# A change to a kernel

A Trainium2 kernel in raw Bass. Each change is traced through the code before it is run; then its result is given, and at the end why.

## The inputs

From the reference program:

~~~python
D_MODEL = 2048
BATCH = 1
SEQ = 256
DEPTH = 1
CHUNK = 64
Q_BLOCK = 128
HEAD_DIM = 128
D_MIX = D_MODEL
D_SB = D_MIX // 2
D_CH = D_MIX - D_SB
N_HEADS_SB = D_SB // HEAD_DIM
N_HEADS_CH = D_CH // HEAD_DIM
LEFT_CHUNKS = 8
BAND = LEFT_CHUNKS + 1
REL_CLIP = 256
N_REL = REL_CLIP + CHUNK
D_IN = 4 * D_SB + 4 * D_CH
NORM_EPS = 1e-6
NEG_BIG = -1e30
MLA_NOPE = 128
MLA_ROPE = 64
MLA_V = 128
MLA_HEADS = D_MODEL // MLA_V
MLA_Q_RANK = 768
MLA_KV_RANK = 512
MLA_QK = MLA_NOPE + MLA_ROPE
ROPE_THETA = 10000.0
SWA_HEAD_DIM = 64
SWA_HEADS = D_MODEL // SWA_HEAD_DIM
SWA_KV_HEADS = 4
SWA_GROUP = SWA_HEADS // SWA_KV_HEADS
WINDOW = 128
BLOCK = 128
REL_BUCKETS = 32
REL_MAX_DIST = 128
D_FF = 5632
CONV_WIDTH = 3
EPS = 1e-6
NEG = -1e30
MLA_IN = MLA_Q_RANK + MLA_KV_RANK + MLA_ROPE
SWA_Q = SWA_HEADS * SWA_HEAD_DIM
SWA_KV = SWA_KV_HEADS * SWA_HEAD_DIM
N_BRANCH = 2
IN_COLS = MLA_IN + SWA_Q + 2 * SWA_KV + N_BRANCH * D_MODEL
_drawn_inputs = setup_inputs
def setup_inputs(seed=0):
    out = dict(first_inputs(seed))
    for name, value in second_inputs(seed + 1).items():
        if name != "x":
            out[name + "_2"] = value
    return out
def setup_inputs(seed=0):
    import zlib
    import numpy as np
    out = dict(_drawn_inputs(seed))
    spreads = {}
    factors = {'norm_g': 6.122,
     'q_norm_g': 8.0,
     'k_norm_g': 8.0,
     'rel_bias': 8.0,
     'g_q_lat_2': 50.392,
     'g_kv_lat_2': 23.096,
     'sinks_2': 56.128,
     'conv_b_2': 200.0,
     'c_2': 3.509,
     'w_ada_2': 3.298,
     'b_ada_2': 8.0,
     'g_pre_mix_2': 8.0,
     'g_post_mix_2': 8.0,
     'w_in_2': 4.818,
     'w_uq_2': 5.144,
     'w_ukv_2': 4.839,
     'rel_bias_2': 44.38,
     'w_o_2': 4.82,
     'g_pre_ffn_2': 8.0,
     'g_post_ffn_2': 8.0,
     'w_up_2': 4.689,
     'conv_w_2': 4.679,
     'w_down_2': 4.686}
    for name, (base, spread) in spreads.items():
        noise = np.random.default_rng([zlib.crc32(name.encode()), seed]).standard_normal(out[name].shape)
        drawn = base * np.exp(spread * noise) if base else spread * noise
        out[name] = __import__('jax').numpy.asarray(drawn.astype(out[name].dtype))
    for name, factor in factors.items():
        out[name] = (out[name] * factor).astype(out[name].dtype)
    return out
~~~

## The kernel

This version passes the check below. Parts that the changes do not touch are left out, as marked.

~~~python
from contextlib import ExitStack, contextmanager
import numpy as np
import concourse.bass as bass
from concourse import mybir
F32 = mybir.dt.float32
F32R = mybir.dt.float32r
BF16 = mybir.dt.bfloat16
ALU = mybir.AluOpType
ACT = mybir.ActivationFunctionType
AX = mybir.AxisListType
ds = bass.ds
P = 128
SEQ = 256
ST = SEQ // P
D = 2048
KT = D // P
PANEL = 512
SLOTS = KT // 2
AHEAD = 3
RING = 4
EPS = 1e-6
NEG = -1e30
HD = 128
# ... lines 24 to 37 left out
C_ADA, C_CONVB, C_CONVW = 128, 256, 384
# ... lines 39 to 47 left out
        if self.i is not None and key in self.stride:
# ... lines 49 to 52 left out
    def ready(self, sem, k=1):
        return self._next(("ready", sem.name), k) + self.credits.get(sem.name, 0)
    def free(self, sem, k=1):
        return self._next(("free", sem.name), k)
    def skip(self, sem, k=1, what="ready"):
# ... lines 58 to 62 left out
            what, sem = name.split("_", 1)
            keys[(what, sem)] = k
        before = dict(self.count)
# ... lines 66 to 74 left out
def block_kernel(nc, x, norm_g, w_in, q_norm_g, k_norm_g, rel_bias, w_out, c_2, w_ada_2, b_ada_2,
# ... lines 76 to 79 left out
    with ctx:
        def sb(name, shape, dt=F32):
# ... lines 82 to 89 left out
        def sem(name):
            s = ctx.enter_context(nc.semaphore(name))
            semaphores[name] = s
            return s
        raw = sb("raw", [P, RING, 1024])
        w_hi = sb("w_hi", [P, RING, 1024], F32R)
        w_lo = sb("w_lo", [P, RING, 1024], F32R)
        aT = sb("aT", [P, KT, 2, SEQ], F32R)
        aT_hi, aT_lo = aT[:, :, 0, :], aT[:, :, 1, :]
# ... lines 99 to 102 left out
        def rows(at, width):
            return arena[:, at:at + ST * width].rearrange("p (s n) -> p s n", s=ST)
        X = rows(0, D)
# ... lines 106 to 117 left out
        MIX = rows(4096, D)
        G_MIX = arena[:, 8192:8192 + D]
        G_FFN = arena[:, 4096:4096 + D]
        H_FFN = rows(6144, D)
        YT = arena[:, 6144:6144 + FT * SEQ].rearrange("p (f t) -> p f t", f=FT)
        JUNK = arena[:, 10240:10240 + 8 * PANEL].rearrange("p (b n) -> p b n", b=8)
        B_MIX = arena[:, 4096:4096 + D]
        ADA_GT1 = arena[:, 6144:6144 + D]
        ADA_SH2 = [arena[:, at:at + D] for at in (14336, 10240)]
# ... lines 127 to 147 left out
        stat = sb("stat", [P, 16])
# ... lines 149 to 153 left out
        GATES = (rows(18432, PANEL), rows(12288, PANEL))
        squares = sb("squares", [P, 4 * ST])
# ... lines 156 to 158 left out
        PS = ctx.enter_context(nc.psum_tensor("PS", [P, 8, 512], F32))
        B_T, B_S0, B_S1, B_P, B_O = 2, 3, 4, 5, 7
# ... lines 161 to 173 left out
        landed = [sem(f"landed{i}") for i in range(RING)]
        hi_ready, lo_ready = sem("hi_ready"), sem("lo_ready")
        chunk_used = sem("chunk_used")
        acc_ready = sem("acc_ready")
        acc_free = [sem("acc_free0"), sem("acc_free1")]
# ... lines 179 to 185 left out
        x_again, rope_landed = sem("x_again"), sem("rope_landed")
# ... lines 187 to 194 left out
        act_step, dve_step, pool_step = sem("act_step"), sem("dve_step"), sem("pool_step")
        var_ready, std_ready = sem("var_ready"), sem("std_ready")
        x2_ready = sem("x2_ready")
# ... lines 198 to 211 left out
        kr_staged, kr_T, kr_ready = sem("kr_staged"), sem("kr_T"), sem("kr_ready")
        lat_inv = sem("lat_inv")
        acc_zeroed, row_landed, ffn_row_landed = sem("acc_zeroed"), sem("row_landed"), sem("ffn_row_landed")
        spread_done, g_read, g_copied = sem("spread_done"), sem("g_read"), sem("g_copied")
        conv_b, conv_sum = sem("conv_b"), sem("conv_sum")
        conv_a, conv_d, conv_s, y_done = sem("conv_a"), sem("conv_d"), sem("conv_s"), sem("y_done")
# ... lines 218 to 223 stand in the diff
        def part_of(buf, m, width):
            if width == PANEL:
                return buf[:, m % RING, :]
            return buf[:, m % RING, :].rearrange("p (k n) -> p k n", k=2)[:, :, 0:width]
        def lat_width(m):
            return LAT - 2 * PANEL if 2 * SLOTS <= m < 3 * SLOTS else PANEL
        block = ctx.enter_context(nc.Block())
        PE_PANEL = dict(ready_lo_ready=8, free_acc_free0=1, free_acc_free1=1)
        LANDED = {f"ready_landed{r}": 16 for r in range(RING)}
        ACT_PANEL = dict(**{k: 2 * v for k, v in LANDED.items()}, free_chunk_used=8)
        DVE_PANEL = dict(ready_hi_ready=8)
        START_B = (1, 3)
        X_PIECES = ((0, 256), (256, 512), (512, 1024), (1024, 1536), (1536, D))
        COLUMNS = ((0, 1), (2, 3), (4,), (5,), (6,), (7,), (), ())
        def due(slot, after, start, before):
            j, odd = divmod(slot - after, 2)
# ... lines 240 to 245 stand in the diff
            T = Tally(sp, credits)
            n_raw, n_ada, n_bias = [0], [0], [0]
            def load(src, first=False):
                m = n_raw[0]
                n_raw[0] += 1
                if not first:
                    sp.wait_ge(lo_ready, T.ready(lo_ready))
                dst = raw[:, m % RING, :]
# ... lines 254 to 256 left out
                sp.dma_start(dst, src).then_inc(landed[m % RING], 16)
            def load_chunk(w, j, c0, first=False, width=PANEL):
                load(w[2 * P * j:2 * P * (j + 1), ds(c0, width)].rearrange("(k p) n -> p k n", p=P), first)
            def load_ada(row, c0):
                j = n_ada[0] % 2
                n_ada[0] += 1
                sp.wait_ge(ada_done, T.free(ada_done))
                sp.dma_start(ada_raw[:, j, :], w_ada_2[0, ds(row, P), ds(c0, 1024)]).then_inc(ada_landed[j], 16)
            def panel(w, c0, following, beside=None, width=PANEL):
                for slot in range(SLOTS):
                    if slot + RING < SLOTS:
                        load_chunk(w, slot + RING, c0, width=width)
                    else:
                        following(slot + RING - SLOTS)
                    if beside is not None:
                        beside(slot)
# ... lines 273 to 284 left out
            for j, (a, b) in enumerate(X_PIECES):
                sp.dma_start(X[:, :, a:b], x[0, :, a:b].rearrange("(s p) n -> p s n", p=P)).then_inc(x_landed[j], 16)
# ... lines 287 to 314 left out
            def ada_piece(part, kt0):
                def beside(i, slot):
                    if slot % 2 == 0:
                        load_ada(i * (2 * P) + (kt0 + slot // 4) * P, part * D + 1024 * (slot // 2 % 2))
                return beside
# ... lines 320 to 367 left out
            with T.loop(KT, ready_lo_ready=8, free_ada_done=2) as i:
                up_panel(i + 1, i)
            with T.loop(4, ready_lo_ready=8) as i:
                up_panel(i + (KT + 1))
            up_panel(21, last=True)
            with T.loop(FT // 2 - 2, ready_lo_ready=4) as i:
                for j in range(2):
                    for half in range(2):
                        load_down(i * 2 + (2 + j), half)
            for half in range(2):
                for j in range(2):
# ... lines 379 to 385 stand in the diff
        def _(pool):
            T = Tally(pool, credits)
            def select(dst, keep_if, base, channel, step, fill):
                return nc.gpsimd.affine_select(out=dst, in_=dst, compare_op=keep_if, fill=fill, base=base,
                                               pattern=[[step, dst.shape[1]]], channel_multiplier=channel)
# ... lines 391 to 404 left out
            nc.gpsimd.nop().then_inc(const_ready, 1)
# ... lines 406 to 425 left out
            pool.wait_ge(acc_free[1], credits["acc_free1"] + 9)
# ... lines 427 to 466 left out
            pool.wait_ge(acc_free[1], credits["acc_free1"] + 16 + 4 + 4 + 6 + 1)
# ... lines 468 to 481 left out
            pool.wait_ge(acc_free[1], credits["acc_free1"] + 16 + 4 + 4 + 6 + 8 + 1)
# ... lines 483 to 500 left out
            nc.gpsimd.memset(ADA_SH2[1], 0.0).then_inc(acc_zeroed, 1)
            nc.gpsimd.dma_start(G_MIX, bass.AP(g_post_mix_2.tensor, 0, [[0, P], [1, D]])).then_inc(row_landed, 16)
            pool.wait_ge(x_saved, 32)
            pool.wait_ge(gates_used, credits["gates_used"] + 4 + 4 + 4)
            nc.gpsimd.dma_start(B_MIX, bass.AP(b_ada_2.tensor, GT1 * D, [[0, P], [1, D]])).then_inc(row_landed, 16)
            for s in range(ST):
                nc.gpsimd.dma_start(X[:, s, :], x1_dram[s * P:(s + 1) * P, :]).then_inc(x_again, 16)
            pool.wait_ge(rows_T, 8 + 8 + 8 + 5 + 8)
            nc.gpsimd.memset(ADA_GT2, 0.0).then_inc(acc_zeroed, 1)
            pool.wait_ge(acc_zeroed, 6)
# ... lines 511 to 516 stand in the diff
            n = [0]
            def split(width=PANEL):
                m = n[0]
                n[0] += 1
                act.wait_ge(landed[m % RING], T.ready(landed[m % RING], 16))
                act.wait_ge(chunk_used, T.free(chunk_used))
                nc.scalar.activation(part_of(w_hi, m, width), part_of(raw, m, width), ACT.Copy).then_inc(hi_ready, 1)
            for at, src in ((C_NORM, norm_g), (C_C, c_2)):
                act.dma_start(PARAM[at:at + KT, 0, :], src.rearrange("a (r n) -> (a r) n", n=P)).then_inc(norm_landed, 16)
            give(act, "qkT_full", "pT_full", "sb_qkT", "sb_w_done")
            nc.scalar.preload_act_table_set("natural_log_exp_and_others")
# ... lines 528 to 534 stand in the diff
                act.wait_ge(std_ready, T.ready(std_ready))
                r = stat[:, 8 + at:8 + at + n]
                nc.scalar.activation(r, stat[:, at:at + n], ACT.Ln).then_inc(act_step, 1)
                act.wait_ge(act_step, T.ready(act_step))
                nc.scalar.activation(r, r, ACT.Exp, scale=-0.5).then_inc(var_ready, 1)
            def columns_hi(j, dst, gain=None, shift=None, banks=B_T):
                act.wait_ge(rows_T, T.ready(rows_T))
                bank = PS[:, banks + j % 4, :]
                if gain is None:
                    last = nc.scalar.activation(dst[:, 2 * j:2 * j + 2, :], bank.rearrange("p (k t) -> p k t", k=2),
                                                ACT.Copy)
# ... lines 546 to 569 left out
            def after_S(kind, i=None, j=None):
# ... lines 571 to 575 left out
                for e in range(n):
# ... lines 577 to 579 left out
                    for t, (a, b) in enumerate(((0, P), (P, 384))):
                        last = nc.scalar.activation(s_sb[:, e, a:b], s_sb[:, e, a:b], ACT.Exp,
                                                    bias=smx[:, 4 + n * t + e:5 + n * t + e],
                                                    accum_out=smx[:, 8 + n * t + e:9 + n * t + e])
# ... lines 584 to 590 left out
            def squares_b(p):
                for s in range(ST):
                    act.wait_ge(acc_free[s], T.ready(acc_free[s]))
                    for j in range(PANEL // HD):
                        nc.scalar.activation(full[:, 0:HD], QKV_B[:, s, ds(p * PANEL + j * HD, HD)], ACT.Square,
                                             accum_out=mean_b[:, s, ds(p * (PANEL // HD) + j, 1)]).then_inc(act_step, 1)
# ... lines 597 to 626 left out
            def copy_out(dst, chunks=SLOTS, row_scale=None):
                for s in range(ST):
                    products(s, chunks)
                    d = dst(s)
                    nc.scalar.activation(d, PS[:, s, 0:d.shape[-1]], ACT.Copy,
                                         scale=row_scale(s) if row_scale else 1.0).then_inc(acc_free[s], 1)
            def gate(func, gates=GATES[1], row_scale=None):
# ... lines 634 to 636 left out
                for s in range(ST):
                    products(s)
                    nc.scalar.activation(gates[:, s, :], PS[:, s, :], func,
                                         scale=row_scale(s) if row_scale else 1.0).then_inc(acc_free[s], 1)
            SP_ = ACT_PANEL
            norm = (lambda k: col[:, C_NORM + k:C_NORM + k + 1], lambda k: zero_c[:])
            def x_square(s, half):
                for j in range(3 + 2 * half):
                    act.wait_ge(x_landed[j], 16)
                nc.scalar.activation(X_SQ, X[:, s, 1024 * half:1024 * (half + 1)], ACT.Square,
                                     accum_out=squares[:, 2 * s + half:2 * s + half + 1]).then_inc(act_step, 1)
# ... lines 648 to 658 left out
            for slot in range(SLOTS):
# ... lines 660 to 665 left out
                if slot == 5:
                    for s in range(ST):
                        x_square(s, 1)
                    act.nop().then_inc(var_ready, 1)
# ... lines 670 to 675 left out
            act.nop().then_inc(sums_b_ready, 1)
# ... lines 677 to 681 left out
            nc.scalar.activation(inv_b[:], inv_b[:], ACT.Exp, scale=-0.5).then_inc(inv_b_ready, 1)
# ... lines 683 to 699 left out
            T.skip(acc_ready, 2)
            T.skip(chunk_used, 2 * SLOTS)
# ... lines 702 to 704 left out
            def heads(slot, start, before):
                if h := due(slot, 3, start, before):
                    sb_C(h[2] % 2) if h[0] == "sb" else after_P(h[0])
                if (h := due(slot, 2, start, before)) and h[0] != "sb":
                    after_S(*h)
                if (h := due(slot, 1, start, before)) and h[0] == "sb":
# ... lines 711 to 726 stand in the diff
                for s in range(ST):
                    act.wait_ge(acc_free[s], T.ready(acc_free[s]))
                    square(X[:, s, ds(p * PANEL, PANEL)], squares[:, ds(p + 4 * s, 1)])
            first_panel(aT_hi)
            nc.scalar.preload_act_table_set("natural_log_exp_and_others")
            x1_squares(0)
# ... lines 733 to 736 left out
            act.nop().then_inc(var_ready, 1)
# ... lines 738 to 747 left out
            for slot in range(SLOTS):
                if slot == SLOTS - 1:
                    for s in range(ST):
                        products(s)
                        nc.scalar.activation(KR[:, s, :], PS[:, s, LAT - 2 * PANEL - ROPE:LAT - 2 * PANEL], ACT.Copy)
                        nc.scalar.activation(LATR[:, s, 2 * PANEL:LAT], PS[:, s, 0:LAT - 2 * PANEL], ACT.Copy)\
                            .then_inc(acc_free[s], 1)
# ... lines 755 to 762 left out
            nc.scalar.activation(krT[0:ROPE, :], PS[0:ROPE, B_O, 0:SEQ], ACT.Copy).then_inc(kr_ready, 1)
            act.wait_ge(x_saved, 32)
            for c in range(3):
                for k in range(QT - 1):
                    split()
                    if c == 0 and k < 4:
                        part, s = divmod(k, ST)
                        act.wait_ge(acc_free[s], 1 + 16 + 4 + 3)
                        square(LATR[:, s, 0:Q_RANK] if part == 0 else LATR[:, s, Q_RANK:Q_RANK + KV_RANK],
                               squares[:, k:k + 1])
                    if c == 0 and k == 3:
                        act.nop().then_inc(var_ready, 1)
# ... lines 775 to 777 left out
                for half in range(2):
                    for s in range(ST):
                        products(s if half else 0, QT)
                        nc.scalar.activation(Q[:, s, 1024 * c + PANEL * half:1024 * c + PANEL * (half + 1)],
                                             PS[:, 2 * half + s, :], ACT.Copy,
                                             scale=stat[:, 10 + s:11 + s]).then_inc(acc_free[s], 1)
# ... lines 784 to 793 left out
            panel(("mla", 0))
            with T.loop(3, **SP_, **HEADS4) as i:
                panel(("mla", i + 1), ("mla", i))
            T.skip(acc_ready, 4)
            T.skip(chunk_used, 4 * SLOTS)
            panel(("swa", 0), ("mla", 3), ACT.Sigmoid)
            with T.loop(3, **GATED, **HEADS4, ready_act_step=1, free_gates_used=1) as i:
                panel(("swa", i + 1), ("swa", i), ACT.Sigmoid)
# ... lines 802 to 809 stand in the diff
            def first_squares():
# ... lines 811 to 830 stand in the diff
                    act.wait_ge(chunk_used, T.ready(chunk_used, SLOTS))
                for k in parts:
                    last = nc.scalar.activation(halves[b][k], PS[:, bank + 2 * k, SEQ:2 * SEQ], ACT.Copy)
                last.then_inc(conv_b, 1)
            def taps(pair, b, summed=None):
                act.wait_ge(conv_sum, summed or T.ready(conv_sum))
                act.wait_ge(y_done, T.free(y_done))
                for k, (dst, tile) in enumerate(((conv_g[b], pair), (conv_u[b], pair + FT))):
                    last = nc.scalar.activation(dst, halves[b][k], ACT.Identity,
                                                bias=col[:, ds(tile + C_CONVB, 1)],
                                                scale=col[:, ds(tile + (C_CONVW + 2 * P), 1)])
                last.then_inc(conv_a, 1)
            def silu(b):
                act.wait_ge(conv_d, T.ready(conv_d))
                nc.scalar.activation(conv_g[b], conv_g[b], ACT.Silu).then_inc(conv_s, 1)
            def y_split(kt, slot):
                nc.scalar.activation(aT_hi[:, slot, :], YT[:, ds(kt, 1), :].rearrange("p a t -> p (a t)"),
                                     ACT.Copy).then_inc(y_hi, 1)
# ... lines 849 to 890 left out
            y_split(FT - 3, 1)
            split()
            split()
            y_split(FT - 2, 0)
            y_split(FT - 1, 3)
# ... lines 896 to 907 stand in the diff
            n = [0]
            def split(width=PANEL):
                m = n[0]
                n[0] += 1
                dve.wait_ge(hi_ready, T.ready(hi_ready))
                nc.vector.tensor_tensor(part_of(w_lo, m, width), part_of(raw, m, width),
                                        part_of(w_hi, m, width).bitcast(F32), ALU.subtract).then_inc(lo_ready, 1)
            def link(ins):
                ins.then_inc(dve_step, 1)
                dve.wait_ge(dve_step, T.ready(dve_step))
            give(dve, "acc_free0", "acc_free1", "ada_done", "s_read", "o_done", "bias_used", "conv_sum", "y_done", "gates_used",
                 "sb_o_done")
            def products(s, chunks=SLOTS):
                if s == 0:
                    dve.wait_ge(acc_ready, T.ready(acc_ready))
                else:
                    dve.wait_ge(chunk_used, T.ready(chunk_used, chunks))
            def gated(s, squares=False):
                if squares:
                    dve.wait_ge(gate_ready, T.ready(gate_ready))
                else:
                    dve.wait_ge(acc_free[s], T.ready(acc_free[s]))
# ... lines 930 to 933 left out
            def copy_out(dst, chunks=SLOTS):
                for s in range(ST):
                    products(s, chunks)
                    d = dst(s)
                    nc.vector.tensor_copy(d, PS[:, s, 0:d.shape[-1]]).then_inc(acc_free[s], 1)
            def scaled_out(dst):
                for s in range(ST):
                    products(s)
                    nc.vector.tensor_scalar(dst(s), PS[:, s, :], stat[:, 8 + s:9 + s], None, ALU.mult)\
                        .then_inc(acc_free[s], 1)
# ... lines 944 to 949 left out
            def ada(acc, half, kt):
# ... lines 951 to 955 left out
                nc.vector.scalar_tensor_tensor(out=part, in0=ada_raw[:, j, :], scalar=silu_c[:, ds(kt, 1)],
                                               in1=part, op0=ALU.mult, op1=ALU.add).then_inc(ada_done, 1)
# ... lines 958 to 964 left out
            def mod_sums(part, bank):
# ... lines 966 to 969 left out
                nc.vector.tensor_tensor(mod[:, part, :], total, col[:, C_ADA + KT * part:C_ADA + KT * (part + 1)],
                                        ALU.add).then_inc(mod_ready, 1)
                T.skip(mod_ready)
            def gain(j, g, part):
                dve.wait_ge(mod_ready, T.ready(mod_ready, 0))
                nc.vector.scalar_tensor_tensor(out=gains[:, j, :], in0=mod[:, part, :], scalar=1.0,
                                               in1=col[:, g:g + KT], op0=ALU.add, op1=ALU.mult).then_inc(mod_ready, 1)
                dve.wait_ge(mod_ready, T.ready(mod_ready))
            def mean(at, widths, parts=1):
                dve.wait_ge(var_ready, T.ready(var_ready))
                n = ST * len(widths)
                v = stat[:, at:at + n]
                link(nc.vector.tensor_reduce(v, squares[:, 0:n * parts].rearrange("p (s j) -> p s j", s=n), AX.X,
                                             ALU.add))
                for j, width in enumerate(widths):
                    last = nc.vector.tensor_scalar(v[:, ST * j:ST * (j + 1)], v[:, ST * j:ST * (j + 1)], 1.0 / width,
                                                   EPS, ALU.mult, ALU.add)
                last.then_inc(std_ready, 1)
            def newton(r, v, t):
# ... lines 989 to 994 stand in the diff
            def diagonals(at, n=ST):
                for j in range(n):
                    last = nc.vector.tensor_scalar(diag[:, j, :], ident[:], stat[:, 8 + at + j:9 + at + j], None,
                                                   ALU.mult)
                last.then_inc(rows_ready, 2)
            def columns_lo(j, dst, hi, gain=None, shift=None, banks=B_T):
                dve.wait_ge(aT_hi_ready, T.ready(aT_hi_ready))
                bank = PS[:, banks + j % 4, :]
# ... lines 1003 to 1010 left out
                if gain is not None:
# ... lines 1012 to 1016 left out
                    bank = full
# ... lines 1018 to 1115 left out
            def ada_piece(acc, p, slot, kt0):
                if slot % 2 == 0:
                    ada(acc, slot // 2 % 2, p * 2 + (kt0 + slot // 4))
# ... lines 1119 to 1279 left out
            def panel(p, start, before, out, acc=None):
                for slot in range(SLOTS):
                    split()
                    if acc is not None:
                        ada_piece(acc, p, slot, 0)
                    elif slot == SLOTS - 1:
                        out(p)
                    heads(slot, start, before)
                if acc is not None:
                    out(p)
# ... lines 1290 to 1328 left out
            nc.vector.nop().then_inc(rows_ready, 2)
            def o_slot(slot):
                ada_piece(ADA_SH2[1], 0, slot, 8)
                if slot in (3, 6):
                    half = slot // 6
                    cols = slice(1024 * half, 1024 * (half + 1))
                    dve.wait_ge(spread_done, half + 1)
                    dve.wait_ge(row_landed, 32)
                    nc.vector.tensor_tensor(B_MIX[:, cols], PS[:, B_G:B_G + 2, :].rearrange("p b n -> p (b n)"),
                                            B_MIX[:, cols], ALU.add).then_inc(g_read, 1)
                    dve.wait_ge(g_read, half + 1)
                    link(nc.vector.tensor_tensor(G_MIX[:, cols], B_MIX[:, cols], G_MIX[:, cols], ALU.mult))
            def o_out(i, rows=range(ST)):
                cols = slice(PANEL * i, PANEL * (i + 1))
                for s in rows:
                    gated(s, squares=True)
                    nc.vector.tensor_tensor(MIX[:, s, cols], PS[:, 2 * (i % 2) + s, :], G_MIX[:, cols],
# ... lines 1346 to 1373 stand in the diff
                for k in parts:
                    last = nc.vector.tensor_tensor(halves[b][k], PS[:, bank + 2 * k, 0:SEQ], halves[b][k], ALU.add)
                last.then_inc(conv_sum, 1)
            def taps(pair, b):
                dve.wait_ge(conv_a, T.ready(conv_a))
                for tap, shift in ((1, 1), (0, 2)):
                    for k, (dst, tile) in enumerate(((conv_g[b], pair), (conv_u[b], pair + FT))):
                        last = nc.vector.scalar_tensor_tensor(
                            out=dst[:, shift:SEQ], in0=halves[b][k][:, 0:SEQ - shift],
                            scalar=col[:, ds(tile + (C_CONVW + P * tap), 1)], in1=dst[:, shift:SEQ],
                            op0=ALU.mult, op1=ALU.add)
# ... lines 1385 to 1387 left out
            def product(pair, b):
                dve.wait_ge(conv_s, T.ready(conv_s))
                nc.vector.tensor_tensor(YT[:, ds(pair, 1), :].rearrange("p a t -> p (a t)"), conv_g[b], conv_u[b],
                                        ALU.mult).then_inc(y_done, 1)
            def y_split(kt, slot):
                dve.wait_ge(y_hi, T.ready(y_hi))
                nc.vector.tensor_tensor(aT_lo[:, slot, :], YT[:, ds(kt, 1), :].rearrange("p a t -> p (a t)"),
                                        aT_hi[:, slot, :].bitcast(F32), ALU.subtract).then_inc(y_ready, 1)
# ... lines 1396 to 1456 left out
            def gained(s, b):
                dve.wait_ge(bank_squared, 4 * s + b + 1)
                nc.vector.tensor_tensor(H_FFN[:, s, PANEL * b:PANEL * (b + 1)], PS[:, 4 * s + b, :],
                                        G_FFN[:, PANEL * b:PANEL * (b + 1)], ALU.mult).then_inc(h_ready, 1)
            def mean_square(s):
                dve.wait_ge(bank_squared, 4 * s + 4)
                v = stat[:, s:s + 1]
                link(nc.vector.tensor_reduce(v, squares[:, 4 * s:4 * s + 4], AX.X, ALU.add))
                nc.vector.tensor_scalar(v, v, 1.0 / D, EPS, ALU.mult, ALU.add).then_inc(std_ready, 1)
            def final(s, b):
                cols = slice(PANEL * b, PANEL * (b + 1))
                nc.vector.scalar_tensor_tensor(out=X[:, s, cols], in0=H_FFN[:, s, cols], scalar=stat[:, 8 + s:9 + s],
                                               in1=X[:, s, cols], op0=ALU.mult, op1=ALU.add).then_inc(fin_ready, 1)
            for b in range(4):
# ... lines 1471 to 1476 stand in the diff
            gained(1, 1)
            final(0, 1)
# ... lines 1479 to 1489 stand in the diff
            T = Tally(pe, credits)
            n = [0]
            give(pe, "chunk_used", "qk_transposed", "scores_done", "p_transposed", "o_ready", "sb_transposed",
                 "sb_zdone", "sb_cum", "sb_o_ready")
            def three(dst, a_hi, a_lo, w_h, w_l, first, last):
                passes = ((a_hi, w_h), (a_hi, w_l), (a_lo, w_h))
                for j, (l, r) in enumerate(passes):
                    mm = pe.matmul(dst, l, r, start=first and j == 0, stop=last and j == 2)
                return mm
            def chunk(slot, kts, a_hi=None, a_lo=None, width=PANEL, k0=0, bank=0, wait=True):
                a_hi, a_lo = a_hi or aT_hi, a_lo or aT_lo
                m = n[0] % RING
                n[0] += 1
                pe.wait_ge(lo_ready, T.ready(lo_ready))
                wh = w_hi[:, m, :].rearrange("p (k n) -> p k n", k=2)
                wl = w_lo[:, m, :].rearrange("p (k n) -> p k n", k=2)
                for s in range(ST):
                    if slot == 0 and wait:
                        pe.wait_ge(acc_free[s], T.free(acc_free[s]))
                    for k in range(2):
                        kt = 2 * slot + k
                        mm = three(PS[:, bank + s, 0:width], a_hi[:, k0 + kt, s * P:(s + 1) * P], a_lo[:, k0 + kt, s * P:(s + 1) * P],
                                   wh[:, k, 0:width], wl[:, k, 0:width], kt == 0, kt == kts - 1)
# ... lines 1513 to 1518 stand in the diff
            def transpose_group(j, src, scale=None, banks=B_T):
                for k in range(2):
                    for s in range(ST):
                        dst = PS[:, banks + j % 4, SEQ * k + P * s:SEQ * k + P * (s + 1)]
                        if scale is None:
                            tr = pe.transpose(dst, src(s, 2 * j + k), ident[:])
                        else:
                            tr = pe.matmul(dst, src(s, 2 * j + k), diag[:, scale(2 * j + k) + s, :], start=True,
                                           stop=True)
                tr.then_inc(rows_T, 1)
            def first_panel(src, scale=None, banks=B_T, step=None):
# ... lines 1530 to 1541 left out
            def spread(acc, bank, parts):
                for b, part in enumerate(parts):
                    mm = pe.matmul(PS[:, bank + b, :], ones[:], acc[:, PANEL * part:PANEL * (part + 1)], start=True,
                                   stop=True)
                mm.then_inc(spread_done, 1)
# ... lines 1547 to 1551 left out
            def ada_reduce(acc):
                for k in range(KT):
                    mm = pe.matmul(PS[:, B_O, k:k + 1], acc[:, P * k:P * (k + 1)], ones[:, 0:1], start=True, stop=True)
                mm.then_inc(ada_cols, 1)
# ... lines 1556 to 1565 left out
            def head_S(kind):
                pe.wait_ge(qkT_full, T.ready(qkT_full))
                pe.wait_ge(s_read, T.free(s_read))
                for e in range(2 if kind == "swa" else 1):
                    p0, p1 = (SWA_D * e, SWA_D * (e + 1)) if kind == "swa" else (0, P)
                    for t in range(ST):
                        dst = PS[:, B_S0 + e, P * t:P * t + P * (t + 1)]
                        mm = pe.matmul(dst, qkT[p0:p1, P * t:P * (t + 1)], qkT[p0:p1, SEQ:SEQ + P * (t + 1)],
                                       start=True, stop=kind != "mla")
                        if kind == "mla":
                            mm = pe.matmul(dst, qrT[:, P * t:P * (t + 1)], krT[:, 0:P * (t + 1)], start=False, stop=True)
# ... lines 1577 to 1584 left out
            def head_O(kind, v, heads=1, w=HD):
                pe.wait_ge(pT_full, T.ready(pT_full))
                pe.wait_ge(o_done, T.free(o_done))
                for e in range(heads):
# ... lines 1589 to 1591 left out
                    mm = pe.matmul(dst, pT[:, e, 2 * P:3 * P], v(1), start=False, stop=True)
# ... lines 1593 to 1672 left out
            def panel(start=None, before=None, columns_read=None):
                for slot in range(SLOTS):
                    chunk(slot, KT)
                    if columns_read is not None and slot == 0:
                        pe.wait_ge(mod_ready, columns_read)
                    if h := due(slot, 4, start, before):
                        if h[0] == "sb":
                            sb_O(h[1] * 4 + h[2])
                        else:
                            head_O(h[0], values(*h), *((2, SWA_D) if h[0] == "swa" else ()))
                    if h := due(slot, 3, start, before):
                        sb_C(h[2] % 2) if h[0] == "sb" else head_P(h[0])
                    if h := due(slot, 1, start, before):
                        sb_Z(h[2] % 2) if h[0] == "sb" else head_S(h[0])
                    if h := due(slot, 0, start, before):
                        sb_T() if h[0] == "sb" else head_T(h[0], h[2])
# ... lines 1689 to 1721 left out
            for c in range(3):
                for kt in range(QT):
                    m = n[0] % RING
                    n[0] += 1
                    pe.wait_ge(lo_ready, T.ready(lo_ready))
                    for half in range(2):
                        for s in range(ST):
                            if kt == 0 and (c or half == 0):
                                pe.wait_ge(acc_free[s], T.free(acc_free[s]))
                            cols = slice(PANEL * half, PANEL * (half + 1))
                            mm = three(PS[:, 2 * half + s, :], latT_hi[:, kt, s * P:(s + 1) * P],
                                       latT_lo[:, kt, s * P:(s + 1) * P], w_hi[:, m, cols], w_lo[:, m, cols],
                                       kt == 0, kt == QT - 1)
                            if kt == QT - 1 and (half, s) != (1, 1):
                                mm.then_inc(acc_ready, 1)
                    mm.then_inc(chunk_used, 1)
# ... lines 1738 to 1758 left out
            panel(None, ("swa", 3))
            with T.loop(3, **PE_PANEL) as i:
                panel()
            keep_busy(20, B_G)
            def o_step(slot, columns):
                columns(slot + 1)
                chunk(slot, KT)
                if slot in (2, 5):
                    if slot == 2:
                        pe.wait_ge(ada_done, credits["ada_done"] + 64 + 32 + 16 + 32)
                    else:
# ... lines 1770 to 1778 stand in the diff
                m = n[0] % RING
                n[0] += 1
                pe.wait_ge(lo_ready, T.ready(lo_ready))
                wh = w_hi[:, m, :].rearrange("p (k n) -> p k n", k=4)
                wl = w_lo[:, m, :].rearrange("p (k n) -> p k n", k=4)
                def tiles(e, ks):
                    bank = (B_UP1 if odd else 0) + 2 * (slot % 2) + e
                    cols = slice(P * e, P * (e + 1))
                    if slot == 0 and 0 in ks:
                        pe.wait_ge(conv_sum, T.free(conv_sum))
                    for k in ks:
                        kt = 4 * (slot // 2) + k
                        pe.matmul(PS[:, bank, :], wh[:, k, cols], aT[:, kt, :, :], start=kt == 0, stop=False)
                        mm = pe.matmul(PS[:, bank, 0:SEQ], wl[:, k, cols], aT[:, kt, 0, :], start=False,
                                       stop=kt == KT - 1)
                    return mm
                if columns is None:
                    mm = [tiles(e, range(4)) for e in range(2)][-1]
                else:
                    for half in range(2):
                        columns(2 * (slot // 2) + half + 1)
                        mm = [tiles(e, range(2 * half, 2 * half + 2)) for e in range(2)][-1]
                mm.then_inc(chunk_used, 1)
            keep_busy(60, B_G)
            pe.wait_ge(acc_free[0], 1 + N_PANELS)
            pe.wait_ge(acc_free[1], 1 + N_PANELS)
# ... lines 1805 to 1816 left out
            def down(j, at, s, half, first, last, used=False):
                for c in range(2):
                    cols = slice(PANEL * c, PANEL * (c + 1))
                    mm = three(PS[:, 4 * s + 2 * half + c, :], aT_hi[:, j, s * P:(s + 1) * P],
                               aT_lo[:, j, s * P:(s + 1) * P], w_hi[:, at, cols], w_lo[:, at, cols], first, last)
                    if last:
                        mm.then_inc(down_done, 1)
                if used:
                    mm.then_inc(chunk_used, 1)
# ... lines 1826 to 1829 left out
            at = taken(4)
# ... lines 1831 to 1840 left out
            with T.loop(FT // 2 - 2, ready_y_ready=2, ready_lo_ready=4) as i:
                for j in range(2):
                    pe.wait_ge(y_ready, T.ready(y_ready))
                    at = taken(2)
# ... lines 1845 to 1849 left out
            at = taken(4)
# ... lines 1851 to 1894 left out
~~~

## The check

Each version is built for the chip and then run in the instruction-level simulator with its race detector on. The run must end, and the outputs must be finite and agree with the reference within bounds. A version can fail by a data race, a semaphore race, a deadlock, NaN or inf, wrong values, a read of memory that it has not written, or a refusal by the build. The simulator fills memory that was never written with NaN and refuses most reads of bytes that still belong to an earlier tile.

## Change 1, to the kernel above

~~~diff
--- before.py
+++ after.py
@@ -218,6 +218,7 @@
         y_hi, y_ready = sem("y_hi"), sem("y_ready")
         down_done, bank_squared, h_ready, fin_ready = (
             sem("down_done"), sem("bank_squared"), sem("h_ready"), sem("fin_ready"))
+        r_ready, h_scaled, fin_pool = sem("r_ready"), sem("h_scaled"), sem("fin_pool")
         def give(eng, *names):
             for name in names:
                 eng.nop().then_inc(semaphores[name], credits[name])
@@ -240,6 +241,7 @@
             who = start if j >= 0 else before
             return None if odd or who is None else (*who, j % 4)
         FINAL_ORDER = ((0, 0), (0, 1), (0, 2), (0, 3), (1, 0), (1, 1), (1, 2), (1, 3))
+        BY_POOL = ((0, 2), (0, 3), (1, 3))
         N_PANELS = 16 + 4 + 3 + 1 + 6 + 8 + 4 + 4 + 4 + 4
         @block.sync
         def _(sp):
@@ -379,7 +381,10 @@
                     load_down(FT - 2 + j, half)
             for k, (s, b) in enumerate(FINAL_ORDER):
                 cols = slice(PANEL * b, PANEL * (b + 1))
-                sp.wait_ge(fin_ready, k + 1)
+                if (s, b) in BY_POOL:
+                    sp.wait_ge(fin_pool, BY_POOL.index((s, b)) + 1)
+                else:
+                    sp.wait_ge(fin_ready, sum(p not in BY_POOL for p in FINAL_ORDER[:k + 1]))
                 sp.dma_start(out[0, s * P:(s + 1) * P, cols], X[:, s, cols]).then_inc(stored, 16)
             sp.wait_ge(stored, 16 * 4 * ST)
         @block.gpsimd
@@ -511,6 +516,10 @@
             nc.gpsimd.dma_start(ADA_GT2[0:1, :], b_ada_2[:, GT2 * D:(GT2 + 1) * D]).then_inc(ffn_row_landed, 16)
             pool.wait_ge(rows_ready, 8)
             nc.gpsimd.dma_start(G_FFN, bass.AP(g_post_ffn_2.tensor, 0, [[0, P], [1, D]])).then_inc(ffn_row_landed, 16)
+            for k, (s, b) in enumerate(BY_POOL):
+                cols = slice(PANEL * b, PANEL * (b + 1))
+                pool.wait_ge(h_scaled, k + 1)
+                nc.gpsimd.tensor_tensor(X[:, s, cols], X[:, s, cols], H_FFN[:, s, cols], ALU.add).then_inc(fin_pool, 1)
         @block.scalar
         def _(act):
             T = Tally(act, credits)
@@ -528,7 +537,7 @@
             def square(src, total):
                 width = src.shape[-1]
                 dst = s_sb[:, :, :].rearrange("p a b -> p (a b)")[:, 0:width] if width <= Q_RANK else \
-                    PS[:, B_T:B_T + 4, :].rearrange("p b n -> p (b n)")[:, 0:width]
+                    PS[:, B_S1:B_S1 + 2, :].rearrange("p b n -> p (b n)")[:, 0:width]
                 nc.scalar.activation(dst, src, ACT.Square, accum_out=total).then_inc(act_step, 1)
                 act.wait_ge(act_step, T.ready(act_step))
             def root(at, n=ST):
@@ -711,16 +720,20 @@
                     sb_Z(h[2] % 2)
                 if h := due(slot, 0, start, before):
                     sb_T() if h[0] == "sb" else after_T(h[0], h[2])
-            def panel(start=None, before=None, func=None, gates=GATES[1]):
-                for slot in range(SLOTS):
-                    split()
+            def panel(start=None, before=None, func=None, gates=GATES[1], ahead=0, more=0):
+                for slot in range(SLOTS):
+                    if slot >= ahead:
+                        split()
                     if slot == SLOTS - 1 and func is not None:
                         gate(func, gates, inv_x if func == ACT.Silu else None)
+                        for _ in range(more):
+                            split()
                         if func == ACT.Silu:
                             nc.scalar.preload_act_table_set("natural_log_exp_and_others")
                     heads(slot, start, before)
-            for start, before in ((("sb", 0), None), (("sb", 1), ("sb", 0)), (None, ("sb", 1)), (None, None)):
-                panel(start, before, ACT.Silu, GATES[0])
+            for p, (start, before) in enumerate(((("sb", 0), None), (("sb", 1), ("sb", 0)), (None, ("sb", 1)),
+                                                 (None, None))):
+                panel(start, before, ACT.Silu, GATES[0], ahead=int(p > 0), more=int(p < 3))
             for s in range(ST):
                 T.skip(acc_free[s], 12)
             def x1_squares(p):
@@ -802,8 +815,8 @@
             panel(None, ("swa", 3), ACT.Sigmoid)
             with T.loop(3, **GATED, ready_act_step=1, free_gates_used=1) as i:
                 panel(func=ACT.Sigmoid)
-            def mix_squares(p):
-                for s in range(ST):
+            def mix_squares(p, rows=range(ST)):
+                for s in rows:
                     products(s)
                     square(PS[:, 2 * (p % 2) + s, :], squares[:, p + 4 * s:p + 4 * s + 1])
                     act.nop().then_inc(gate_ready, 1)
@@ -811,20 +824,31 @@
                 nc.scalar.preload_act_table_set("natural_log_exp_and_others")
                 mix_squares(0)
             first_panel(aT_hi, out=first_squares)
-            for p in range(1, 4):
+            for p in range(1, 3):
                 for slot in range(SLOTS - 1):
                     split()
                 mix_squares(p)
-                if p == 3:
-                    act.nop().then_inc(var_ready, 1)
-                    root(0)
                 split()
-            for j in range(2 * ST):
+            def x2_square(j):
                 s, half = j // 2, j % 2
                 act.wait_ge(x2_ready, j + 1)
                 square(X[:, s, 1024 * half:1024 * (half + 1)], squares[:, 2 * s + half:2 * s + half + 1])
+            for slot in range(SLOTS - 2):
+                split()
+            mix_squares(3, [0])
+            act.nop().then_inc(var_ready, 1)
+            root(0, 1)
+            split()
+            x2_square(0)
+            mix_squares(3, [1])
+            act.nop().then_inc(var_ready, 1)
+            root(1, 1)
+            x2_square(1)
+            x2_square(2)
+            x2_square(3)
             act.nop().then_inc(var_ready, 1)
             root(2)
+            split()
             act.wait_ge(mod_ready, T.ready(mod_ready, 4))
             def cross(b, bank, parts=(0, 1)):
                 if b == 0 and 1 in parts:
@@ -896,12 +920,26 @@
             split()
             split()
             nc.scalar.preload_act_table_set("natural_log_exp_and_others")
-            for s in range(ST):
-                for b in range(4):
-                    act.wait_ge(down_done, 4 * s + b + 1)
-                    nc.scalar.activation(JUNK[:, 4 * s + b, :], PS[:, 4 * s + b, :], ACT.Square,
-                                         accum_out=squares[:, 4 * s + b:4 * s + b + 1]).then_inc(bank_squared, 1)
-                root(s, 1)
+            def bank_square(s, b):
+                act.wait_ge(down_done, 4 * s + b + 1)
+                nc.scalar.activation(JUNK[:, 4 * s + b, :], PS[:, 4 * s + b, :], ACT.Square,
+                                     accum_out=squares[:, 4 * s + b:4 * s + b + 1]).then_inc(bank_squared, 1)
+            def scaled(s, b):
+                act.wait_ge(r_ready, s + 1)
+                act.wait_ge(h_ready, 4 * s + b + 1)
+                h = H_FFN[:, s, PANEL * b:PANEL * (b + 1)]
+                nc.scalar.activation(h, h, ACT.Copy, scale=stat[:, 8 + s:9 + s]).then_inc(h_scaled, 1)
+            for b in range(4):
+                bank_square(0, b)
+            root(0, 1)
+            bank_square(1, 0)
+            bank_square(1, 1)
+            scaled(0, 2)
+            scaled(0, 3)
+            bank_square(1, 2)
+            bank_square(1, 3)
+            root(1, 1)
+            scaled(1, 3)
         @block.vector
         def _(dve):
             T = Tally(dve, credits)
@@ -989,6 +1027,11 @@
                 link(nc.vector.tensor_tensor(t, r, r, ALU.mult))
                 link(nc.vector.scalar_tensor_tensor(out=t, in0=t, scalar=-0.5, in1=v, op0=ALU.mult, op1=ALU.mult))
                 link(nc.vector.scalar_tensor_tensor(out=r, in0=t, scalar=1.5, in1=r, op0=ALU.add, op1=ALU.mult))
+            def row_mean(s, parts):
+                dve.wait_ge(var_ready, T.ready(var_ready))
+                v = stat[:, s:s + 1]
+                link(nc.vector.tensor_reduce(v, squares[:, parts * s:parts * (s + 1)], AX.X, ALU.add))
+                nc.vector.tensor_scalar(v, v, 1.0 / D, EPS, ALU.mult, ALU.add).then_inc(std_ready, 1)
             def inverse_rms(at, n=ST):
                 dve.wait_ge(var_ready, T.ready(var_ready))
                 newton(stat[:, 8 + at:8 + at + n], stat[:, at:at + n], smx[:, 0:n])
@@ -1346,28 +1389,33 @@
                                             ALU.mult).then_inc(acc_free[s], 1)
             dve.wait_ge(acc_zeroed, 5)
             first_panel(o_slot, aT_lo, aT_hi, out=lambda: o_out(0))
-            for p in range(1, 4):
+            for p in range(1, 3):
                 for slot in range(SLOTS - 1):
                     split()
                     ada_piece(ADA_SH2[1], p, slot, 8)
-                if p < 3:
-                    o_out(p)
-                    split()
-            o_out(3, [0])
-            mean(0, [D], 4)
-            o_out(3, [1])
-            inverse_rms(0)
+                o_out(p)
+                split()
+            for slot in range(SLOTS - 2):
+                split()
+                ada_piece(ADA_SH2[1], 3, slot, 8)
+            ada_piece(ADA_SH2[1], 3, 6, 8)
+            def residual(s):
+                inverse_rms(s, 1)
+                dve.wait_ge(acc_free[s], 1 + N_PANELS)
+                for half in range(2):
+                    cols = slice(1024 * half, 1024 * (half + 1))
+                    nc.vector.scalar_tensor_tensor(out=X[:, s, cols], in0=MIX[:, s, cols], scalar=stat[:, 8 + s:9 + s],
+                                                   in1=X[:, s, cols], op0=ALU.mult, op1=ALU.add).then_inc(x2_ready, 1)
+            dve.wait_ge(x_again, 64)
             for s in range(ST):
-                dve.wait_ge(acc_free[s], 1 + N_PANELS)
-            dve.wait_ge(x_again, 64)
-            for j in range(2 * ST):
-                s, cols = j // 2, slice(1024 * (j % 2), 1024 * (j % 2 + 1))
-                nc.vector.scalar_tensor_tensor(out=X[:, s, cols], in0=MIX[:, s, cols], scalar=stat[:, 8 + s:9 + s],
-                                               in1=X[:, s, cols], op0=ALU.mult, op1=ALU.add).then_inc(x2_ready, 1)
+                row_mean(s, 4)
+                o_out(3, [s])
+                residual(s)
             split()
             mod_columns(SH2)
             mean(2, [D], 2)
             inverse_rms(2)
+            split()
             diagonals(2)
             def sums(b, bank, parts=(0, 1)):
                 dve.wait_ge(conv_b, T.ready(conv_b))
@@ -1471,6 +1519,7 @@
                 gained(0, b)
             mean_square(0)
             inverse_rms(0, 1)
+            nc.vector.nop().then_inc(r_ready, 1)
             dve.wait_ge(h_ready, 4)
             final(0, 0)
             gained(1, 0)
@@ -1479,11 +1528,10 @@
             gained(1, 2)
             mean_square(1)
             gained(1, 3)
-            final(0, 2)
-            final(0, 3)
             inverse_rms(1, 1)
+            nc.vector.nop().then_inc(r_ready, 1)
             dve.wait_ge(h_ready, 8)
-            for b in range(4):
+            for b in range(3):
                 final(1, b)
         @block.tensor
         def _(pe):
@@ -1513,6 +1561,23 @@
                     if slot == kts // 2 - 1 and s == 0:
                         mm.then_inc(acc_ready, 1)
                 mm.then_inc(chunk_used, 1)
+            def row_by_row(slots, bank):
+                at = [(n[0] + j) % RING for j in range(len(slots))]
+                n[0] += len(slots)
+                for s in range(ST):
+                    for slot, m in zip(slots, at):
+                        wh = w_hi[:, m, :].rearrange("p (k n) -> p k n", k=2)
+                        wl = w_lo[:, m, :].rearrange("p (k n) -> p k n", k=2)
+                        if s == 0:
+                            pe.wait_ge(lo_ready, T.ready(lo_ready))
+                        for k in range(2):
+                            kt = 2 * slot + k
+                            mm = three(PS[:, bank + s, :], aT_hi[:, kt, s * P:(s + 1) * P], aT_lo[:, kt, s * P:(s + 1) * P],
+                                       wh[:, k, :], wl[:, k, :], False, kt == KT - 1)
+                        if s == 1:
+                            mm.then_inc(chunk_used, 1)
+                        elif slot == SLOTS - 1:
+                            mm.then_inc(acc_ready, 1)
             def keep_busy(n, bank):
                 for _ in range(n):
                     pe.transpose(PS[:, bank, 0:P], ident[:], ident[:])
@@ -1770,9 +1835,12 @@
                         pe.wait_ge(g_read, 1)
                     spread(ADA_GT1, B_G, (0, 1) if slot == 2 else (2, 3))
             first_panel(lambda s, k: QS[:, s, P * k:P * (k + 1)], step=o_step)
-            for p in range(1, 4):
+            for p in range(1, 3):
                 for slot in range(SLOTS):
                     chunk(slot, KT, bank=2 * (p % 2), wait=p > 1)
+            for slot in range(SLOTS - 3):
+                chunk(slot, KT, bank=2)
+            row_by_row(range(SLOTS - 3, SLOTS), 2)
             pe.wait_ge(ada_done, credits["ada_done"] + 64 + 96)
             ada_reduce(ADA_SH2[1])
             def up_chunk(slot, odd, columns=None):
~~~

### Trace

1. The hunks in order.
 - Semaphores `r_ready`, `h_scaled`, `fin_pool` are added, and a tuple `BY_POOL` of three output blocks.
 - SP: each store waits on `fin_pool` or on a recounted `fin_ready`.
 - Pool: three `tensor_tensor` adds X += H_FFN.
 - ACT `square`: wide scratch moves from PSUM banks 2.. to banks 4 and 5.
 - ACT `panel`: `ahead`/`more` pull one split across the gates of the sb panels.
 - ACT `mix_squares` takes rows; output panel 3 does row 0, then row 1, with a root each. Two splits move later.
 - ACT tail: `bank_square` and `scaled` replace the loop.
 - DVE: `row_mean`; per-row `residual`; two splits after the rows; the tail drops `final` for three blocks and adds two nops.
 - PE: `row_by_row` does slots 5 to 7 of output panel 3, banks 2 and 3.

2. SP counts. FINAL_ORDER gives (0,0): `fin_ready` 1; (0,1): 2; (0,2): `fin_pool` 1; (0,3): 2; (1,0): `fin_ready` 3; (1,1): 4; (1,2): 5; (1,3): `fin_pool` 3. DVE issues final (0,0), (0,1), (1,0), (1,1), (1,2): five increments in that order. Pool makes three in `BY_POOL` order. Every threshold is reached by one producer, and `stored` still totals eight DMAs.

3. Pool operands. `X[:, s, cols]` and `H_FFN` are both SBUF, fp32, [128, 512], so GpSimd may use them. Who wrote X last? DVE `residual`, signalled by `x2_ready`; ACT waits for `x2_ready` 4 before `root(2)` and long before `scaled`, so `h_scaled` carries that order to Pool. H_FFN is written by DVE `gained` (`h_ready`), then in place by ACT (`h_scaled`). DVE's remaining `final` calls touch other columns. No unordered pair is left.

4. Tail deadlock? ACT: squares of banks 0 to 3, `root(0, 1)`. DVE: `gained(0, b)` each after `bank_squared`, `mean_square(0)` increments `std_ready`, ACT's Exp gives `var_ready`, Newton runs, the nop gives `r_ready` 1. A nop is not a completion signal, but Newton's last instruction is inside `link`, which waits `dve_step`, so r is complete before the nop. ACT then squares banks 4 and 5, and `scaled(0, 2)` needs `h_ready` 3, `scaled(0, 3)` needs 4, both already due. DVE's `gained(1, 2)` needs `bank_squared` 7, which ACT issues after `scaled(0, 3)`; that waits on nothing later in DVE. `scaled(1, 3)` needs `r_ready` 2 and `h_ready` 8; `gained(1, 3)` precedes the second nop. No cycle. PSUM banks: DVE reads bank 4s+b only after ACT's square of it has completed.

5. Scratch banks. The only `square` wider than 768 is the 1024-wide one of X: 1024 fp32 are exactly two banks, 4 and 5. Could PE be in those banks? Panel 3 writes banks 2 and 3, which is what the old scratch would have hit with row 1 still running. `ada_reduce` writes `B_O` = 7. `keep_busy(60, B_G)` writes `B_G`, whose definition is left out; in the same output phase `spread` uses two banks from `B_G` while `chunk` uses 0 and 1 and transposes use 2 to 5 by default, leaving 6 and 7. The earlier DVE reads of banks 4 and 5 in `columns_lo` precede the `x2_ready` that ACT waits for. The later transposes with the new diagonals need `diagonals(2)`, after all four X squares. The lines after `keep_busy` and its two `acc_free` waits are left out.

6. The sb panels. Splits: panel 0 does 8 + 1, panels 1 and 2 do 7 + 1, panel 3 does 7: 32, as before. Can the extra split block? It follows `gate`, whose row 1 waits for all eight chunks, so the ring place four earlier is free and DVE has passed those chunks; SP's next load needs only that `lo_ready`. The per-ring `landed` order is unchanged. `heads(7)` is merely later. Copy works in any active table set, as the Trainium skill says in its ScalarE page (cheap functions are in every set).

7. Output panel 3 on PE. Chunks 0 to 4 start both banks with start at kt 0 and wait `acc_free`. `row_by_row` passes start False, so bank 2 and bank 3 keep accumulating; the Trainium skill's PSUM page says bits belong to bank and quadrant, and rows have separate banks. Three distinct ring places are held. Row 0 waits `lo_ready` three times; `acc_ready` comes on row 0, slot 7; `chunk_used` comes three times on row 1. Totals per panel, 1 and 8, match `products`.

8. Are slots 5 to 7 split in time? Row 0 needs the 32nd output split before `mix_squares(3, [0])`. Call F the output splits made by the end of `first_panel`. Both ACT and DVE then have F + 8 + 8 + 6 = F + 22. So F must be at least 10. The old code had F + 23 at that point, which proves only F of at least 9. The body of `first_panel` on ACT and DVE is left out; `AHEAD = 3` with `RING = 4` is consistent with F = 11, three ahead, but does not prove it. With F = 11, the 33rd split needs only slot 4's `chunk_used`, and the 34th (ACT's split after `root(0, 1)`) needs slot 5's, released during row 1. Keeping seven splits would have held row 0's squares behind row 1, so the six fits that value. With F = 9 the panel would hang. The printed lines do not show 9.

9. The totals: ACT 6 + 1 + 1 and DVE 6 + 1 + 1 equal the old 8 each. ACT's last split follows `root(2)`; DVE's last follows `inverse_rms(2)`, and waits on nothing circular. DVE's first late split waits for ACT's split before `x2_square(0)`. DVE's ada slots are 0, 2, 4 in the loop and 6 outside it, so `ada_done` still reaches +96. SP's slot-6 ada load sits behind raw load 34, which needs 31 splits; F + 22 covers it for F of 9 or more.

10. Statistics row by row. `row_mean(0, 4)` reads squares 0:4, written at p + 0 for p 0 to 3; row 1 reads 4:8. `x2_square(0)` overwrites column 0 only after `x2_ready` 1, which follows DVE's reduction. `x2_square(1)` to `(3)` write columns 1 to 3. `mean(2, [D], 2)` reads 0:4 as pairs. ACT emits var nop, Exp, var nop, Exp, var nop, Exp; DVE waits row_mean, inverse, row_mean, inverse, mean, inverse: six to six in the same order. `std_ready` is three to three.

11. `residual(s)` waits `acc_free[s]` at 1 + N_PANELS, reached by `o_out(3, [s])` itself, so MIX is written. `x_again` 64 comes from Pool DMAs that wait on earlier phases only. ACT's square of bank 3 and DVE's read of bank 2 touch different banks.

12. Weighing. The handshakes that can be read all close. The riskiest new access is row 0's early read of bank 2, closed by `mm.then_inc(acc_ready, 1)` at row 0, slot 7, provided the unseen lead of `first_panel` is at least two splits; otherwise the hang of step 8 would come first. The `keep_busy` bank is the smaller doubt. The forecast is a pass.

Verdict before the run: it passes the check (chance of passing: 75 in 100).

### Result

The version passed the check. It also gave the right result on a Trainium2 chip.

## Why change 1 passed

A near version failed with a data race:

~~~text
PsumBankConflict: PSUM bank conflict (core 0): Activation WRITE(PS) and the earlier PE WRITE(PS) both use PSUM bank 3, partitions 0-31, and nothing orders them: the earlier instruction is PE instruction #5322 and engine Activation is only synchronized with PE instructions through #5310.
Prior Instruction I-12286 :  PE Matmult out=[dt.float32@PS_set+1536:[[4096, 128], [1, 512]]] in=[dt.float32r@w_hi_set+1536:[[4096, 128], [1, 512]], dt.float32r@aT_set+8064:[[8192, 128], [1, 128]]] start_tensor_calc=False stop_tensor_calc=True tile_size=(128, 128) tile_position=(0, 0)  update:S[chunk_used]++1
[cut]
~~~

From that version to this one:

~~~diff
--- before.py
+++ after.py
@@ -538,5 +538,5 @@
                 width = src.shape[-1]
                 dst = s_sb[:, :, :].rearrange("p a b -> p (a b)")[:, 0:width] if width <= Q_RANK else \
-                    PS[:, B_T:B_T + 4, :].rearrange("p b n -> p (b n)")[:, 0:width]
+                    PS[:, B_S1:B_S1 + 2, :].rearrange("p b n -> p (b n)")[:, 0:width]
                 nc.scalar.activation(dst, src, ACT.Square, accum_out=total).then_inc(act_step, 1)
                 act.wait_ge(act_step, T.ready(act_step))
~~~

The easy place to break is the square of X's row 0 while PE still accumulates row 1 of the last output panel. `row_by_row(range(SLOTS - 3, SLOTS), 2)` uses bank 2 for row 0 and bank 3 for row 1. ACT issues `x2_square(0)` before `mix_squares(3, [1])`, so it has not yet waited for the panel's last `chunk_used`.

`square` of 1024 columns writes a scratch output to PSUM. With `B_T` = 2 that output covers banks 2 and 3. In the near version the message's `PS_set+1536` is 3 × 512, bank 3, and `aT_set+8064` is 15 × 512 + 256 + 128: kt 15, the low part, row 1. That is the last matmul of slot 7, the one that increments `chunk_used`. The Activation write is likely `x2_square(0)`. ACT was synchronized through #5310, twelve instructions earlier: likely two slots of six matmuls, so through row 1's slot 5.

`PS[:, B_S1:B_S1 + 2, :]` moves the scratch to banks 4 and 5, which this panel's matmuls do not touch. The Trainium skill's PSUM page gives the rule: two engines may not use one bank and quadrant at once. The message reports it as an unordered pair.

The trace in hindsight. The forecast was right. Step 5 decided it: it gave banks 4 and 5 for the 1024-wide scratch and said of banks 2 and 3 that "the old scratch would have hit with row 1 still running", which is the near version's fault. 

Step 8 rested on the left-out body of `first_panel` and a guess of F = 11. The pass rules out 9, which would have hung. The near message fits 11: the 34th split waits for slot 5, and 5322 − 5310 = 12 matmuls are slots 6 and 7. Step 5's bank for `keep_busy`, from the unprinted `B_G`, was also inferred; the pass reports no conflict there. Step 9's ada load order used left-out SP lines.

To carry over. When a change lets one row's follow-up work start while another row's matmuls still run, check the PSUM banks of throwaway outputs too, such as the destination of a square taken only for its sum, against the banks still accumulating.
